# A change to a kernel

A Trainium2 kernel in raw Bass. Each change is traced through the code before it is run; then its result is given, and at the end why.

## The inputs

From the reference program:

~~~python
D_MODEL = 1024
BATCH = 1
SEQ = 512
DEPTH = 2
N_EVEN = (DEPTH + 1) // 2
N_ODD = DEPTH // 2
F32 = jnp.float32
NORM_EPS = 1e-6
D_FF = 2816
CONV_WIDTH = 4
LRU_WIDTH = D_MODEL // 2
LRU_BLOCKS = 8
LRU_BLOCK = LRU_WIDTH // LRU_BLOCKS
LRU_C = 8.0
RWKV_WIDTH = D_MODEL // 2
RWKV_HEADS = 8
RWKV_HEAD_DIM = RWKV_WIDTH // RWKV_HEADS
DECAY_RANK = 64
ICLR_RANK = 64
GATE_RANK = 128
RWKV_GN_EPS = 64e-5
SHIFT_WIDTH = 3 * RWKV_WIDTH + DECAY_RANK + ICLR_RANK + GATE_RANK
AB_IN = 2 * LRU_WIDTH + SHIFT_WIDTH
AB_MIX = LRU_WIDTH + RWKV_WIDTH
DN_HEADS = 8
DN_HEAD_DIM = 128
DN_WIDTH = DN_HEADS * DN_HEAD_DIM
DN_CHUNK = 64
C_IN = 4 * DN_WIDTH + 2 * DN_HEADS
kernel_name = 'hybrid_rglru_rwkv7_gdn_macaron'
~~~

The reference program's inputs, by name, type and shape:

~~~text
x: float32 [1, 512, 1024]
ffn_norm: float32 [2, 2, 1024]
ffn_w_gate: float32 [2, 2, 1024, 2816]
ffn_w_up: float32 [2, 2, 1024, 2816]
ffn_w_down: float32 [2, 2, 2816, 1024]
mix_norm: float32 [2, 1024]
final_norm: float32 [1024]
ab_w_in: float32 [1, 1024, 2816]
lru_conv_w: float32 [1, 4, 512]
lru_conv_b: float32 [1, 512]
lru_gate_a_w: float32 [1, 8, 64, 64]
lru_gate_a_b: float32 [1, 512]
lru_gate_x_w: float32 [1, 8, 64, 64]
lru_gate_x_b: float32 [1, 512]
lru_a_param: float32 [1, 512]
rwkv_mu: float32 [1, 1792]
rwkv_w0: float32 [1, 512]
rwkv_w2: float32 [1, 64, 512]
rwkv_a0: float32 [1, 512]
rwkv_a2: float32 [1, 64, 512]
rwkv_g2: float32 [1, 128, 512]
rwkv_k_k: float32 [1, 512]
rwkv_k_a: float32 [1, 512]
rwkv_r_k: float32 [1, 8, 64]
rwkv_ln_w: float32 [1, 512]
rwkv_ln_b: float32 [1, 512]
ab_w_out: float32 [1, 1024, 1024]
c_w_in: float32 [1, 1024, 4112]
dn_conv_w: float32 [1, 4, 3072]
dn_A_log: float32 [1, 8]
dn_dt_bias: float32 [1, 8]
dn_norm: float32 [1, 128]
c_w_out: float32 [1, 1024, 1024]
~~~

## The kernel

This version passes the check below. Parts that the changes do not touch are left out, as marked.

~~~python
from contextlib import ExitStack, contextmanager
import concourse.bass as bass
import numpy as np
from concourse import mybir
ALU = mybir.AluOpType
ACT = mybir.ActivationFunctionType
F32 = mybir.dt.float32
F32R = mybir.dt.float32r
P = 128
SEQ = 512
D_MODEL = 1024
D_FF = 2816
# ... lines 13 to 15 left out
AB_BLOCKS = 22
# ... lines 17 to 19 left out
CHUNK = 64
NCHUNK = SEQ // CHUNK
TT = SEQ // P
# ... lines 23 to 46 left out
    same = s // CHUNK == t // CHUNK
# ... lines 48 to 55 left out
        self.eng, self.sem, self.base, self.n = eng, sem, 0, 0
# ... lines 57 to 61 left out
    def link(self, ins):
        self.inc(ins)
        self.wait()
class Again:
    def __init__(self, name, sem, base):
        self.name, self.sem, self.base = name, sem, base
# ... lines 68 to 106 left out
def hybrid_trunk_kernel(nc, x, params, const, w_gate, w_up, w_down, ab_in, ab_out, lru_a, lru_x,
                        rwkv_wa, rwkv_g, c_in, c_tail, c_out, out, plan=("ffn0", "ab", "ffn1", "ffn2", "c", "ffn3")):
    units, base = [], {}
    for phase in plan:
        base[phase] = len(units)
# ... lines 112 to 132 left out
    with ExitStack() as ctx:
        arena_words = 53180
        ctx.enter_context(nc.sbuf_tensor("arena", [P, arena_words], F32))
        arena_at = nc.sbuf_base - 4 * arena_words
        def at(name, offset, shape, dtype=F32):
            words = int(np.prod(shape[1:]))
            assert offset + words <= arena_words, name
            return nc.alloc_sbuf_tensor_at(name, list(shape), dtype, offset=arena_at + 4 * offset)
        Q = 4 * SEQ
        X_AT = 0
        H_AT = X_AT + KB * SEQ
        ACT_AT = H_AT + 2 * KB * SEQ
        RAW_AT = ACT_AT + 2 * FB * SEQ
        WS_AT = RAW_AT + RING * UNIT
# ... lines 147 to 150 left out
        PARAM_AT = CONST_AT + NCONST
# ... lines 152 to 163 left out
        PRM = at("PRM", PARAM_AT, [P, NPARAM])
# ... lines 165 to 167 left out
        def half(name):
            i = len(CONSTS) * P + HALVES.index(name) * CHUNK
            return CST[:, i:i + CHUNK].unsqueeze(1).to_broadcast([P, NCHUNK, CHUNK])
# ... lines 171 to 173 left out
        PS = ctx.enter_context(nc.psum_tensor("banks", [P, 8, SEQ], F32))
        BANK = [PS[:, i, :] for i in range(8)]
        GATE, UP, DOWN, SQ = BANK[0:2], BANK[2:4], BANK[4:6], BANK[6]
        def sem(name):
            return ctx.enter_context(nc.semaphore(name))
# ... lines 179 to 183 left out
        unit_done = sem("unit_done")
# ... lines 185 to 197 left out
        def quad(name, at_word):
            return at(name, at_word, [P, 4, SEQ])
# ... lines 200 to 202 left out
        FACTORS = at("FACTORS", ACT_AT + 4 * Q, [P, 7, 4, SEQ])
        CUM, CPRE = quad("CUM", ACT_AT + 6 * Q), FACTORS[:, 0]
        LOW = at("LOW", ACT_AT + 7 * Q, [P, SEQ])
        LW = at("LW", ACT_AT + 7 * Q + 2 * SEQ, [P, 2, 4, P])
        KF, KKSQ = quad("KF", ACT_AT + 8 * Q), quad("KKSQ", ACT_AT + 9 * Q)
        WA2 = at("WA2", ACT_AT + 7 * Q + SEQ, [P, SEQ])
        AL, KN, PINV = quad("AL", ACT_AT + 2 * Q), quad("KN", ACT_AT + 3 * Q), quad("PINV", ACT_AT + 5 * Q)
        T2, BV = quad("T2", ACT_AT + Q), quad("BV", ACT_AT + Q)
        VF, RF = quad("VF", ACT_AT + 9 * Q), FACTORS[:, 6]
# ... lines 212 to 218 stand in the diff
        YA_HI = at("YA_HI", ACT_AT, [P, 4, SEQ], F32R)
        YA_LO = at("YA_LO", ACT_AT + 3 * Q, [P, 4, SEQ], F32R)
        YB_HI = at("YB_HI", ACT_AT + 10 * Q, [P, 4, SEQ], F32R)
        YB_LO = at("YB_LO", ACT_AT + 8 * Q, [P, 4, SEQ], F32R)
        MORE_HI = at("MORE_HI", ACT_AT + 6 * Q, [P, 2, KB * P], F32R)
# ... lines 224 to 229 left out
        MKM = [at(f"MKM{b}", TMP_AT + (2 + b) * SEQ, [P, NCHUNK, CHUNK]) for b in range(2)]
        STAGE = at("STAGE", RAW_AT + 10 * SEQ, [P, 1, SEQ])
        TMPQ = quad("TMPQ", TMP_AT)
        PAD = at("PAD", TMP_AT, [P, 2, 516])
        SPARE_AT = (PARAM_AT + NPARAM + 7) // 8 * 8
# ... lines 235 to 241 stand in the diff
        LRU_SCALE = SMALL[:, 15, :]
        LRU_NSCALE = SMALL[:, 14, :]
# ... lines 244 to 257 left out
        staged, level_begun = sem("staged"), sem("level_begun")
        z_kept, fold_ready = sem("z_kept"), sem("fold_ready")
# ... lines 260 to 264 left out
        cum_ready, exp_ready, kk_sq = sem("cum_ready"), sem("exp_ready"), sem("kk_sq")
        norm_sum_mm, ss_max, inv_norm_ready, bon_in, bon_mm = sem("norm_sum_mm"), sem("ss_max"), sem("inv_norm_ready"), sem("bon_in"), sem("bon_mm")
        bv_ready, fm_ready, tr_mm, tr_read = sem("bv_ready"), sem("fm_ready"), sem("tr_mm"), sem("tr_read")
        mat_mm, mat_ready, xt1_ready = pair_of("mat_mm"), pair_of("mat_ready"), pair_of("xt1_ready")
        x1_turned, token_mm, token_read = pair_of("x1_turned"), pair_of("token_mm"), pair_of("token_read")
# ... lines 270 to 277 stand in the diff
        pool_step = sem("pool_step")
        mixer_done = {"ab": sem("ab_core_done"), "c": sem("c_core_done")}
        UW_ = SEQ
        def c_unit(name, k, n=TT):
            return at(name, ACT_AT + k * UW_, [P, n, P])
# ... lines 283 to 285 left out
        KQV = [[[at(f"KQV{b}{k}{s}", ACT_AT + (8 + 6 * b + 2 * k + s) * UW_, [P, SEQ]) for s in range(2)] for k in range(3)]
               for b in range(2)]
        CS = []
# ... lines 289 to 305 left out
        HALF_BANK = TT * CHUNK
        def two_banks(first, rows=slice(0, P), upper=False):
            return PS[rows, first:first + 2, HALF_BANK * upper:HALF_BANK * (upper + 1)].rearrange("p b (e c) -> p b e c", c=CHUNK)
        def mask_by_head(name):
            return half(name).rearrange("p (b e) c -> p b e c", b=2)
# ... lines 311 to 314 left out
        def row_by_head(row):
            return row.rearrange("p (b e c) -> p b e c", b=2, c=CHUNK)
        def by_head(t, rows=slice(0, P), cols=slice(0, CHUNK)):
            return t[rows, :, cols].rearrange("p (b e) c -> p b e c", b=2)
        def crossed(r):
            return slice(P - r.stop, P - r.start)
        def head_block(first, rows, e, upper=False):
            at_col = HALF_BANK * upper + e % TT * CHUNK
            return PS[rows, first + e // TT, at_col:at_col + CHUNK]
        SQUARES = [c_unit(f"c_SQUARES{s}", 42 + s) for s in range(2)]
        OSQ = [c_unit(f"OSQ{s}", 27 + 10 * s) for s in range(2)]
# ... lines 326 to 331 left out
        TF = at("TF", TMP_AT + 3 * SEQ, [P, SEQ])
        BETA, GSUM = TL[:, 0], TL[:, 17]
        EG, KDEC, CD = TL[:, 4], TL[:, 5], TL[:, 6]
        KSS, LNK, SQK, OSS, OV, RN = (SC[:, k] for k in range(6))
        BR2, QN = (SC[:, 6], SC[:, 7]), (SC[:, 8], SC[:, 9])
# ... lines 337 to 347 stand in the diff
        ]
        spare = iter(after_ab if "ab" in plan else [(k, 0) for k, _ in after_ab])
# ... lines 350 to 440 left out
        def _(pe):
# ... lines 442 to 503 left out
            def chunk_blocks():
# ... lines 505 to 521 stand in the diff
                    pe.wait_ge(z_read, AB_BLOCKS)
                for r, c in chunk_blocks():
                    mm = pe.matmul(head_block(4 * z, r, c), w["TM"][r, c, :], w["XX"][r, c, :], start=True, stop=True)
# ... lines 525 to 531 left out
            def pe_level_u(q, z, l):
                w = INV[z]
                pe.wait_ge(xx_read[z], 5 * q + l)
                pe.sem_inc(level_begun, 1)
                for a, f, c in four_ways:
                    mm = pe.matmul(head_block(4 * z, f, c), w["TM"][a, c, :], w["XX"][a, c, :], start=True, stop=True)
                mm.then_inc(u_mm[z], 1)
            def pe_level_xx(q, z, l):
                w = INV[z]
                pe.wait_ge(iu_ready[z], 5 * q + l + 1)
                pe.wait_ge(xt_turned[z], 4 * q + l)
                pe.sem_inc(level_begun, 1)
                for a, f, c in four_ways:
                    mm = pe.matmul(head_block(4 * z, a, c, upper=True), w["XT"][f, c, :], w["IU"][f, c, :], start=True, stop=True)
                mm.then_inc(xx_mm[z], 1)
# ... lines 547 to 571 left out
            for phase in plan:
# ... lines 573 to 590 left out
                if phase == "ab":
# ... lines 592 to 604 left out
                    for t in range(2, AB_BLOCKS):
# ... lines 606 to 635 left out
                        if t == 20:
                            for b in range(4):
# ... lines 638 to 641 left out
                                pe.matmul(aux_bank(24 + b)[:, :], con("ones_half"), T2[:, b, :],
                                          start=True, stop=True).then_inc(bon_mm, 1)
                    pe.wait_ge(tr_read, 4)
                    pe.wait_ge(fm_ready, 4)
                    def triangle_product(q, z):
# ... lines 647 to 652 stand in the diff
                        elif z:
                            pe.wait_ge(bv_ready, 4)
                        for r, a, c in four_ways:
                            cc = slice(c * CHUNK, (c + 1) * CHUNK)
                            mm = pe.matmul(head_block(4 * z + 2, a, c), AL[r, b, cc], CPRE[r, b, cc], start=True, stop=True)
                        mm.then_inc(mat_mm[z], 1)
                    def key_products(q, z):
                        b = 2 * q + z
                        pe.wait_ge(mat_ready[z], 4 * q + 1)
                        for r, a, c in four_ways:
                            cc = slice(c * CHUNK, (c + 1) * CHUNK)
                            mm = pe.matmul(both_blocks(4 * z + 2, a, c), KF[r, b, cc], FACTORS[r, 0:7:6, b, cc], start=True, stop=True)
                        mm.then_inc(mat_mm[z], 1)
# ... lines 666 to 674 stand in the diff
                        pe.wait_ge(mat_ready[z], 4 * q + 4)
                        for r, a, c in four_ways:
                            cc = slice(c * CHUNK, (c + 1) * CHUNK)
                            pe.matmul(head_block(4 * z + 2, r, c), TKM[z][a, c, :], VT[a, b, cc], start=True, stop=True)
                        for r, a, c in four_ways:
# ... lines 680 to 685 stand in the diff
                            triangle_product(0, 1)
                        if q == 0:
                            key_products(q, 0)
# ... lines 689 to 701 stand in the diff
                        pe_level_u(q, 0, 1)
                        pe_first_xx(q, 1)
                        back_product(q, 1)
# ... lines 705 to 770 stand in the diff
                        pe.matmul(BANK[b][:, :], con("ones_half"), YF[:, b, :], start=True, stop=True).then_inc(mean_mm, 1)
# ... lines 772 to 783 left out
                if phase == "c":
                    n, u0 = norm_of[phase], base[phase]
# ... lines 786 to 1040 left out
        def _(act):
            def split_hi(c, i, done=None, dst=None):
                cols = units[c][1]
                act.wait_ge(w_landed[c % RING], 16 * (c // RING + i + 1))
                if done is not None:
                    act.wait_ge(unit_done, done)
                elif fits(c + 4 * i - SPLIT + 1):
                    act.wait_ge(unit_done, c + 4 * i - SPLIT + 1)
                act.activation(WS[:, 0, c % SPLIT, 0:cols] if dst is None else dst, RAW[:, c % RING, 0:cols], ACT.Copy).then_inc(hi_ready, 1)
# ... lines 1050 to 1072 left out
            def ffn_hi(phase, i, j):
                q = ffn_index[phase] * (FB // 2) + i
                act.wait_ge(prod_ready[j], q + 1)
                act.activation(A[:, 0, 2 * i + j, :], US[:, j, :], ACT.Copy).then_inc(ahi_ready[j], 1)
            def branch_hi(b):
                act.wait_ge(ya_ready, b + 1)
                act.activation(YA_HI[:, b, :], GG[:, b, :], ACT.Copy).then_inc(ya_hi, 1)
# ... lines 1080 to 1085 stand in the diff
                               ACT.Copy).then_inc(xx_read[z], 1)
            def inside_copied(q, z):
                act.wait_ge(token_mm[z], q + 1)
                for k in range(2):
# ... lines 1090 to 1108 stand in the diff
            act.activation(SMALL[:, 0, :], ACC[:, 0:4], ACT.Square)
            split_hi(0, 0)
            for i in range(KB // 2):
                act.wait_ge(x_landed[i], 32 if i == 0 else 16)
                for j in range(2):
                    w = norm_cols[0] + 2 * i + j
                    act.activation(H[:, 0, 2 * i + j, :], X[:, 2 * i + j, :], ACT.Copy,
                                   scale=PRM[:, w:w + 1]).then_inc(hhi_ready[j], 1)
# ... lines 1117 to 1128 left out
            for phase in plan:
# ... lines 1130 to 1176 left out
                if phase == "ab":
# ... lines 1178 to 1193 left out
                    for t in range(1, AB_BLOCKS):
# ... lines 1195 to 1244 left out
                        if t == 15:
# ... lines 1246 to 1248 left out
                            act.activation(CPRE[:, :, :], CPRE[:, :, :], ACT.Exp, scale=-DECAY_C).then_inc(exp_ready, 1)
                        if t == 20:
                            for b in range(4):
                                tokens_copied(VT, b, (6, 2)[b // 2], b % 2 == 1, b // 2 * 2 + 2)
# ... lines 1253 to 1265 stand in the diff
                        act.wait_ge(dev_ready, b + 1)
                        act.activation(TMPQ[:, b, :], DF[:, b, :], ACT.Square).then_inc(out_sq_ready, 1)
# ... lines 1268 to 1275 left out
                if phase == "c":
                    n, u0 = norm_of[phase], base[phase]
# ... lines 1278 to 1280 left out
                    def piece():
# ... lines 1282 to 1285 left out
                        if k == 1 and 0 <= t < 24:
# ... lines 1287 to 1290 left out
                            act.activation(c_place(t)[:, :], PAD[:, t % 2, 3:3 + SEQ], ACT.Copy,
                                           scale=par("dn_conv_w", 72 + C_ORDER[t])).then_inc(c_tap.sem, 1)
# ... lines 1293 to 1365 left out
                                act.activation(C_TTH[r, TT * s:TT * (s + 1), :], CS[s]["TT"][r, :, r], ACT.Copy).then_inc(c_tth.sem, 1)
# ... lines 1367 to 1476 left out
        def _(pool):
# ... lines 1478 to 1499 left out
            def triangle(q, z):
# ... lines 1501 to 1508 left out
                pool.tensor_tensor(w["XT"][:, :, :], w["TM"][:, :, :], half("minus1"), ALU.mult).then_inc(xt1_ready[z], 1)
            def branch(b):
                pool.wait_ge(silu_done, b + 1)
                pool.tensor_tensor(GG[:, b, :], XC[:, b, :], GG[:, b, :], ALU.mult).then_inc(ya_ready, 1)
# ... lines 1513 to 1524 stand in the diff
                    pool.wait_ge(lo_ready, base["ab"] + AB_BLOCKS)
                    pool.wait_ge(fm_ready, 4)
                if q or l > 1:
                    pool.wait_ge(tr_mm, 4 * q + 4 + (l if l > 1 else 0))
                pool.tensor_copy(STAGE[:, 0, :], (KF, AL)[q][:, l, :]).then_inc(staged, 1)
            step = Steps(pool, pool_step)
            squares(0)
            for phase in plan:
# ... lines 1533 to 1558 stand in the diff
                    pool.memset(XTF_C[:, :, :], 0.0).then_inc(c_xtf_zero.sem, 1)
# ... lines 1560 to 1565 left out
                        pool.tensor_tensor(C_TM[:, :, :], C_TM[:, :, :], half("ident"), ALU.subtract).then_inc(c_tm.sem, 1)
# ... lines 1567 to 1588 left out
        def _(vec):
# ... lines 1590 to 1668 left out
            for phase in plan:
# ... lines 1670 to 1725 left out
                if phase == "ab":
# ... lines 1727 to 1833 left out
                    def masked(q, z, k):
# ... lines 1835 to 1838 left out
                        vec.tensor_tensor(by_head(dst), two_banks(4 * z + 2, upper=k == 2), mask_by_head(mask),
                                          ALU.mult).then_inc(mat_ready[z], 1)
# ... lines 1841 to 1849 stand in the diff
                    masked(0, 0, 0)
                    masked(0, 1, 0)
                    vec.wait_ge(silu_done, 4)
                    for q in range(2):
# ... lines 1854 to 1868 left out
                        for l in range(2, 5):
                            level_masked(q, 0, l)
                            if l == 4 and q == 0:
                                masked(1, 0, 0)
# ... lines 1873 to 1905 stand in the diff
                        vec.scalar_tensor_tensor(DF[:, b, :], BANK[b][:, :], -1.0 / CHUNK, YF[:, b, :],
                                                 ALU.mult, ALU.add).then_inc(dev_ready, 1)
                    split_lo(u0 + AB_BLOCKS, 0)
                    split_lo(u0 + AB_BLOCKS + 1, 0)
# ... lines 1910 to 1928 left out
                if phase == "c":
                    n, u0 = norm_of[phase], base[phase]
# ... lines 1931 to 2057 left out
                                ins = vec.scalar_tensor_tensor(CS[s]["TT"][:, j, :], b1[:, c], BR2[p % 2][:, s, j:j + 1],
                                                               CS[s]["DT"][:, j, :], ALU.mult, ALU.mult)
# ... lines 2060 to 2109 left out
                                ins = vec.scalar_tensor_tensor(CS[s]["MT"][:, k, :], con("ident"), CD[:, k + 1, h:h + 1], b2[:, cols[k]],
                                                               ALU.mult, ALU.subtract)
# ... lines 2112 to 2121 left out
                                vec.tensor_tensor(CS[s]["NS"][:, k + 1, :], CS[s]["NS"][:, k + 1, :], b2[:, cols[2 + k]],
                                                  ALU.add).then_inc(c_state.sem, 1)
# ... lines 2124 to 2199 left out
~~~

## The check

Each version is built for the chip and then run in the instruction-level simulator with its race detector on. The run must end, and the outputs must be finite and agree with the reference within bounds. A version can fail by a data race, a semaphore race, a deadlock, NaN or inf, wrong values, a read of memory that it has not written, or a refusal by the build. The simulator fills memory that was never written with NaN and refuses most reads of bytes that still belong to an earlier tile.

## Change 1, to the kernel above

~~~diff
--- before.py
+++ after.py
@@ -212,7 +212,11 @@
         GG, VT = quad("GG", ACT_AT + 3 * Q), quad("VT", ACT_AT + 7 * Q)
         KBT = at("KBT", H_AT, [P, 2, 4, SEQ])
         KT, BT = KBT[:, 0], KBT[:, 1]
-        GT, YI = quad("GT", H_AT + 2 * Q), quad("YI", H_AT + 3 * Q)
+        GW = at("GW", H_AT + 2 * Q, [P, 2, 4, SEQ])
+        GT, WT = GW[:, 0], GW[:, 1]
+        NS, MT = quad("NS", H_AT), quad("MT", ACT_AT + 4 * Q)
+        YI, DIAG = quad("YI", ACT_AT + 8 * Q), quad("DIAG", ACT_AT + 9 * Q)
+        PT, PRIOR_STAGE = quad("PT", WS_AT), at("PRIOR_STAGE", WS_AT + Q, [P, 1, SEQ])
         XTF, MBT = quad("XTF", ACT_AT + 5 * Q), quad("MBT", ACT_AT + 6 * Q)
         SH = at("SH", ACT_AT + 2 * Q, [P, NCHUNK, 4, CHUNK])
         YF, DF = quad("YF", ACT_AT + 8 * Q), quad("DF", ACT_AT + 9 * Q)
@@ -235,7 +239,6 @@
         G2 = at("G2", SPARE_AT, [P, SEQ])
         SMALL = at("SMALL", SPARE_AT + SEQ, [P, 16, 4])
         PEND = at("PEND", SPARE_AT + SEQ + 64, [P, 4, NCHUNK])
-        SDEC = at("SDEC", SPARE_AT + SEQ + 96, [P, 4, CHUNK])
         KEEP = at("KEEP", SPARE_AT + SEQ + 96 + 4 * CHUNK, [P, 14])
         LAST_ROOT, LAST_RSTD, LAST_SUM, ROWS = SMALL[:, 0, :], SMALL[:, 1, :], SMALL[:, 3, :], GATE[0]
         first_sums, first_copied, sums_added, rows_ready = (sem(k) for k in ("first_sums", "first_copied", "sums_added", "rows_ready"))
@@ -270,8 +273,10 @@
         tm_ready, u_mm, iu_ready, xx_mm, xx_read = (pair_of("tm_ready"), pair_of("u_mm"), pair_of("iu_ready"),
                                                     pair_of("xx_mm"), pair_of("xx_read"))
         xt_turned = pair_of("xt_turned")
-        predict_mm, predict_added, solve_mm, solve_read, state_mm, state_ready = (sem("predict_mm"), sem("predict_added"), sem("solve_mm"), sem("solve_read"),
-                                                    sem("state_mm"), sem("state_ready"))
+        prior_staged, prior_mm, prior_read, diag_ready = (sem(k) for k in ("prior_staged", "prior_mm", "prior_read", "diag_ready"))
+        inner_mm, inner_act, inner_vec, m_mm, m_copied, m_pool, m_vec, n_mm, n_read = (sem(k) for k in (
+            "inner_mm", "inner_act", "inner_vec", "m_mm", "m_copied", "m_pool", "m_vec", "n_mm", "n_read"))
+        corr_mm, rf_ready, within_mm, state_mm, state_ready = (sem(k) for k in ("corr_mm", "rf_ready", "within_mm", "state_mm", "state_ready"))
         out_mm, out_read, mean_mm, dev_ready, out_sq_ready, out_sq_mm, decay_ready, g_mm, mixed_ready, mixed_hi, mixed_lo = (
             sem(k) for k in ("out_mm", "out_read", "mean_mm", "dev_ready", "out_sq_ready", "out_sq_mm", "decay_ready", "g_mm",
                              "mixed_ready", "mixed_hi", "mixed_lo"))
@@ -337,11 +342,13 @@
         KEY_SUMS, QUERY_SUMS = SC[:, 10], SC[:, 11]
         after_ab = [
             (z_read, 22), (conv_begun, 4), (conv_ready, 4), (silu_done, 4), (norm_sum_mm, 4), (inv_norm_ready, 1), (small_mm, 8), (decay_ready, 1),
-            (predict_mm, 7), (predict_added, 7), (solve_mm, 8), (solve_read, 8), (state_mm, 14), (state_ready, 7),
+            (prior_staged, 4), (prior_mm, 4), (prior_read, 4), (diag_ready, 2), (inner_mm, 4), (inner_act, 6), (inner_vec, 2),
+            (m_mm, 4), (m_copied, 2), (m_pool, 2), (m_vec, 2), (n_mm, 4), (n_read, 4), (corr_mm, 4), (rf_ready, 4), (within_mm, 4),
+            (state_mm, 6), (state_ready, 6),
             (out_mm, 4), (out_read, 4), (out_sq_mm, 4), (out_sq_ready, 4), (mixed_ready, 4), (mixed_hi, 4), (mixed_lo, 4),
             (pad_zero, 1), (small_weights, 96), (gate_mm, 8), (gate_read, 8), (lru_sq, 1), (lru_u2, 1), (lru_root, 1),
             (ya_ready, 4), (ya_hi, 4), (ya_lo, 4), (z_kept, 14), (p_ready, 14), (low_ready, 2), (low_read, 8), (cum_ready, 2),
-            (exp_ready, 3), (fold_ready, 4), (kk_sq, 4), (ss_max, 4), (bon_in, 4), (bon_mm, 4), (bv_ready, 4), (staged, 6), (level_begun, 34), (fm_ready, 4),
+            (exp_ready, 3), (fold_ready, 2), (kk_sq, 4), (ss_max, 4), (bon_in, 4), (bon_mm, 4), (bv_ready, 4), (staged, 6), (level_begun, 37), (fm_ready, 4),
             (tr_mm, 12), (tr_read, 12), (mean_mm, 4), (dev_ready, 4), (g_mm, 4), (sp_act, 2), (sp_vec, 2),
             *((k, n) for ks, n in ((mat_mm, 6), (mat_ready, 8), (xt1_ready, 2), (x1_turned, 2), (token_mm, 2), (token_read, 4),
                                    (tm_ready, 2), (u_mm, 10), (iu_ready, 10), (xx_mm, 10), (xx_read, 10), (xt_turned, 8)) for k in ks),
@@ -505,17 +512,18 @@
                 return [(slice(h * CHUNK, (h + 1) * CHUNK), c) for c in range(NCHUNK) for h in range(2)]
             lo_half, hi_half = slice(0, CHUNK), slice(CHUNK, P)
             four_ways = [(r, crossed(r) if c >= TT else r, c) for k in range(TT) for c in (k, TT + k) for r in (lo_half, hi_half)]
-            def tokens_turned(first, src, b, upper, across):
+            def tokens_turned(first, src, b, upper, across, done=tr_mm):
                 for r, a, c in four_ways:
                     tr = pe.matmul(head_block(first, a if across else r, c, upper), src[r, b, c * CHUNK:(c + 1) * CHUNK],
                                    con("ident")[r, r], start=True, stop=True)
-                tr.then_inc(tr_mm, 1)
+                tr.then_inc(done, 1)
             def pe_first_u(q, z):
                 w = INV[z]
                 pe.wait_ge(x1_turned[z], q + 1)
                 pe.wait_ge(tm_ready[z], q + 1)
                 if z:
                     pe.wait_ge(tr_read, 4 * q + 5)
+                    pe.wait_ge(prior_read, 1)
                 elif q:
                     pe.wait_ge(xx_read[z], 5)
                 else:
@@ -647,6 +655,7 @@
                         b = 2 * q + z
                         if q and z:
                             pe.wait_ge(token_read[1], 2)
+                            pe.wait_ge(prior_read, 4)
                         elif q:
                             pe.wait_ge(token_read[0], 2)
                             pe.wait_ge(tr_read, 8)
@@ -666,9 +675,9 @@
                     def back_product(q, z):
                         b = 2 * q + z
                         pe.wait_ge(mat_ready[z], 4 * q + 3)
-                        for r, c in chunk_blocks():
+                        for r, a, c in four_ways:
                             cc = slice(c * CHUNK, (c + 1) * CHUNK)
-                            mm = pe.matmul(BANK[4 * z + 2][r, cc], AL[r, b, cc], RF[r, b, cc], start=True, stop=True)
+                            mm = pe.matmul(head_block(4 * z + 2, a, c), AL[r, b, cc], RF[r, b, cc], start=True, stop=True)
                         mm.then_inc(mat_mm[z], 1)
                     def inside(q, z):
                         b = 2 * q + z
@@ -680,6 +689,94 @@
                             cc = slice(c * CHUNK, (c + 1) * CHUNK)
                             mm = pe.matmul(head_block(4 * z + 2, r, c, upper=True), VT[a, b, cc], MKM[z][a, c, :], start=True, stop=True)
                         mm.then_inc(token_mm[z], 1)
+                    def inner(b):
+                        q, z = divmod(b, 2)
+                        pe.wait_ge(xx_read[z], 5 * q + 5)
+                        pe.wait_ge(token_read[z], 2 * q + 2)
+                        if b == 0:
+                            pe.wait_ge(prior_read, 4)
+                            pe.wait_ge(token_read[1], 4)
+                        if b == 1:
+                            pe.wait_ge(m_copied, 1)
+                        for r, a, c in four_ways:
+                            cc = slice(c * CHUNK, (c + 1) * CHUNK)
+                            pe.matmul(head_block((6, 6, 0, 4)[b], a, c), XTF[r, b, cc], GT[r, b, cc], start=True, stop=True)
+                            mm = pe.matmul(head_block((6, 6, 0, 4)[b], a, c, upper=True), XTF[r, b, cc], PT[r, b, cc], start=True, stop=True)
+                        mm.then_inc(inner_mm, 1)
+                    def inner_done(b):
+                        pe.wait_ge(inner_act, (2, 4, 5, 6)[b])
+                        if b >= 2:
+                            pe.wait_ge(inner_vec, b - 1)
+                    def transfer(b):
+                        inner_done(b)
+                        pe.wait_ge(tr_read, 9 + b)
+                        if b >= 2:
+                            pe.wait_ge(n_read, b - 1)
+                        for r, a, c in four_ways:
+                            if 0 < c < NCHUNK - 1:
+                                cc = slice(c * CHUNK, (c + 1) * CHUNK)
+                                mm = pe.matmul(head_block((6, 6, 6, 2)[b], r, c), WT[a, b, cc], BT[a, b, cc], start=True, stop=True)
+                        mm.then_inc(m_mm, 1)
+                    def additions(b):
+                        inner_done(b)
+                        if b == 0:
+                            pe.wait_ge(m_copied, 2)
+                        if b == 1:
+                            pe.wait_ge(tr_read, 12)
+                        for r, a, c in four_ways:
+                            if c < NCHUNK - 1:
+                                cc = slice(c * CHUNK, (c + 1) * CHUNK)
+                                to = head_block((6, 2, 0, 4)[b], r, c)
+                                pe.matmul(to, KT[a, b, cc], VT[a, b, cc], start=True, stop=False)
+                                mm = pe.matmul(to, BT[a, b, cc], GT[a, b, cc], start=False, stop=True)
+                        mm.then_inc(n_mm, 1)
+                    def corrections(b):
+                        if b % 2 == 0:
+                            pe.wait_ge(m_vec, b // 2 + 1)
+                        for r, a, c in four_ways:
+                            if c:
+                                cc = slice(c * CHUNK, (c + 1) * CHUNK)
+                                mm = pe.matmul(head_block((6, 6, 2, 2)[b], r, c, upper=b % 2), WT[a, b, cc], MBT[a, b, cc], start=True, stop=True)
+                        mm.then_inc(corr_mm, 1)
+                    def out_block(b, r, c):
+                        return head_block(4 + b // 2 * 2, r, c, upper=b % 2)
+                    def within(b):
+                        if b == 0:
+                            pe.wait_ge(n_read, 4)
+                        if b == 2:
+                            pe.wait_ge(rf_ready, 2)
+                        for r, a, c in four_ways:
+                            cc = slice(c * CHUNK, (c + 1) * CHUNK)
+                            mm = pe.matmul(out_block(b, r, c), GT[a, b, cc], MBT[a, b, cc], start=True, stop=c == 0)
+                        mm.then_inc(within_mm, 1)
+                    heads_of = [(b, slice(h * CHUNK, (h + 1) * CHUNK)) for b in range(4) for h in range(2)]
+                    def state(c, b, r):
+                        return SH[r, c, b, :] if c > 1 else NS[r, b, 0:CHUNK]
+                    def state_step(c):
+                        cc = slice(c * CHUNK, (c + 1) * CHUNK)
+                        if c > 1:
+                            pe.wait_ge(state_ready, c - 1)
+                        for b, r in heads_of:
+                            mm = pe.matmul(BANK[0][r, b * CHUNK:(b + 1) * CHUNK], MT[r, b, cc], state(c, b, r), start=True, stop=True)
+                        mm.then_inc(state_mm, 1)
+                    def carried(c):
+                        cc = slice(c * CHUNK, (c + 1) * CHUNK)
+                        for b, r in heads_of:
+                            mm = pe.matmul(out_block(b, r, c), state(c, b, r), RF[r, b, cc], start=False, stop=True)
+                            if c == NCHUNK - 1 and r.start:
+                                mm.then_inc(out_mm, 1)
+                    def level_pair(q, l, then=None):
+                        pe_level_u(q, 1, l)
+                        pe_level_xx(q, 0, l)
+                        pe.wait_ge(tr_read, l + 4 * q + 4)
+                        pe.wait_ge(staged, l + 3 * q)
+                        if q == 0:
+                            pe.sem_inc(level_begun, 1)
+                        tokens_turned(2, STAGE, 0, upper=False, across=True)
+                        if then is not None:
+                            transfer(then)
+                        pe_level_u(q, 0, l + 1)
+                        pe_level_xx(q, 1, l)
                     for q in range(2):
                         if q == 0:
                             triangle_product(0, 0)
@@ -689,13 +786,15 @@
                             key_products(q, 1)
                             pe.wait_ge(bv_ready, 2)
                             tokens_turned(4, KF, 0, upper=False, across=True)
+                            pe.wait_ge(prior_staged, 1)
+                            tokens_turned(4, PRIOR_STAGE, 0, upper=True, across=False, done=prior_mm)
                             pe_first_u(q, 0)
                         else:
                             pe_first_u(q, 0)
                             key_products(q, 0)
                             key_products(q, 1)
                             pe.wait_ge(xx_read[1], 5)
-                            tokens_turned(4, AL, 0, upper=False, across=False)
+                            tokens_turned(4, AL, 0, upper=False, across=True)
                         pe_first_xx(q, 0)
                         pe_first_u(q, 1)
                         back_product(q, 0)
@@ -705,66 +804,63 @@
                         inside(q, 0)
                         inside(q, 1)
                         pe.wait_ge(token_read[0], 2 * q + 2)
-                        with pe.Fori(1, 4) as l:
-                            pe_level_u(q, 1, l)
-                            pe_level_xx(q, 0, l)
-                            pe.wait_ge(tr_read, l + 4 * q + 4)
-                            pe.wait_ge(staged, l + 3 * q)
-                            pe.sem_inc(level_begun, 1)
-                            tokens_turned(2, STAGE, 0, upper=False, across=q == 0)
-                            pe_level_u(q, 0, l + 1)
-                            pe_level_xx(q, 1, l)
+                        pe.wait_ge(token_read[1], 2 * q + 2)
                         if q == 0:
+                            with pe.Fori(1, 4) as l:
+                                level_pair(0, l)
+                                pe.wait_ge(prior_staged, l + 1)
+                                pe.wait_ge(prior_read, l)
+                                pe.sem_inc(level_begun, 1)
+                                tokens_turned(6, PRIOR_STAGE, 0, upper=False, across=False, done=prior_mm)
                             triangle_product(1, 0)
+                        else:
+                            level_pair(1, 1)
+                            inner(0)
+                            level_pair(1, 2, then=0)
+                            inner(1)
+                            level_pair(1, 3, then=1)
+                            pe.sem_inc(level_begun, 3)
+                            additions(0)
                         pe_level_u(q, 1, 4)
                         pe_last_xx(q, 0)
                         if q == 0:
                             triangle_product(1, 1)
+                        else:
+                            additions(1)
                         pe_last_xx(q, 1)
-                    heads_of = [(b, slice(h * CHUNK, (h + 1) * CHUNK)) for b in range(4) for h in range(2)]
-                    def outputs(c, blocks):
-                        cc = slice(c * CHUNK, (c + 1) * CHUNK)
-                        for b in blocks:
-                            for r in (slice(0, CHUNK), slice(CHUNK, P)):
-                                mm = pe.matmul(BANK[4 + b][r, cc], GT[r, b, cc], MBT[r, b, cc], start=True, stop=c == 0)
-                            if c:
-                                for r in (slice(0, CHUNK), slice(CHUNK, P)):
-                                    mm = pe.matmul(BANK[4 + b][r, cc], SH[r, c, b, :], RF[r, b, cc], start=False, stop=True)
-                            if c == NCHUNK - 1:
-                                mm.then_inc(out_mm, 1)
-                    for c in range(NCHUNK):
-                        cc = slice(c * CHUNK, (c + 1) * CHUNK)
-                        if c == 0:
-                            for z in range(2):
-                                pe.wait_ge(xx_read[z], 10)
-                                pe.wait_ge(token_read[z], 4)
-                                pe.wait_ge(mat_ready[z], 8)
-                            pe.wait_ge(tr_read, 12)
-                            pe.wait_ge(fold_ready, 4)
-                        else:
-                            pe.wait_ge(state_ready, c)
-                            for b, r in heads_of:
-                                mm = pe.matmul(BANK[0][r, b * CHUNK:(b + 1) * CHUNK], CPRE[r, b, cc], SH[r, c, b, :], start=True, stop=True)
-                            mm.then_inc(predict_mm, 1)
-                        if c < NCHUNK - 1:
-                            for b, r in heads_of:
-                                a = crossed(r) if c >= TT else r
-                                mm = pe.matmul(BANK[1][r, b * CHUNK:(b + 1) * CHUNK], KT[a, b, cc], VT[a, b, cc], start=True, stop=True)
-                            mm.then_inc(state_mm, 1)
-                        if c >= 1:
-                            outputs(c - 1, (0, 1))
-                            pe.wait_ge(predict_added, c)
-                        for b, r in heads_of:
-                            mm = pe.matmul(BANK[2][r, b * CHUNK:(b + 1) * CHUNK], XTF[r, b, cc], GT[r, b, cc], start=True, stop=True)
-                        mm.then_inc(solve_mm, 1)
-                        if c >= 1:
-                            outputs(c - 1, (2, 3))
-                        pe.wait_ge(solve_read, c + 1)
-                        if c < NCHUNK - 1:
-                            for b, r in heads_of:
-                                mm = pe.matmul(BANK[3][r, b * CHUNK:(b + 1) * CHUNK], BT[r, b, cc], GT[r, b, cc], start=True, stop=True)
-                            mm.then_inc(state_mm, 1)
-                    outputs(NCHUNK - 1, range(4))
+                    inner(2)
+                    inner(3)
+                    transfer(2)
+                    transfer(3)
+                    additions(2)
+                    additions(3)
+                    corrections(0)
+                    corrections(1)
+                    pe.wait_ge(n_read, 4)
+                    pe.wait_ge(m_pool, 2)
+                    pe.wait_ge(m_vec, 2)
+                    state_step(1)
+                    corrections(2)
+                    corrections(3)
+                    state_step(2)
+                    within(0)
+                    within(1)
+                    state_step(3)
+                    within(2)
+                    within(3)
+                    state_step(4)
+                    pe.wait_ge(rf_ready, 4)
+                    pe.wait_ge(within_mm, 4)
+                    carried(1)
+                    carried(2)
+                    state_step(5)
+                    carried(3)
+                    carried(4)
+                    state_step(6)
+                    carried(5)
+                    carried(6)
+                    pe.wait_ge(state_ready, 6)
+                    carried(7)
                     pe.wait_ge(low_ready, 2)
                     for b in range(4):
                         pe.wait_ge(out_read, b + 1)
@@ -1080,6 +1176,19 @@
             def tokens_copied(dst, b, first, upper, written):
                 act.wait_ge(tr_mm, written)
                 act.activation(row_by_head(dst[:, b, :]), two_banks(first, upper=upper), ACT.Copy).then_inc(tr_read, 1)
+            def prior_copied(b):
+                act.wait_ge(prior_mm, b + 1)
+                act.activation(row_by_head(PT[:, b, :]), two_banks(6 if b else 4, upper=b == 0), ACT.Copy).then_inc(prior_read, 1)
+            def inner_copied(b, k):
+                act.wait_ge(inner_mm, b + 1)
+                act.activation(GW[:, :, b, k * HALF_BANK:(k + 1) * HALF_BANK], PS[:, (6, 6, 0, 4)[b] + k, :].rearrange("p (u c) -> p u c", u=2),
+                               ACT.Copy, scale=-1.0).then_inc(inner_act, 1)
+            def transfer_copied(b):
+                act.wait_ge(m_mm, b + 1)
+                act.activation(row_by_head(MT[:, b, :]), two_banks(6), ACT.Copy).then_inc(m_copied, 1)
+            def additions_copied(b):
+                act.wait_ge(n_mm, b + 1)
+                act.activation(row_by_head(NS[:, b, :]), two_banks((6, 2, 0, 4)[b]), ACT.Copy).then_inc(n_read, 1)
             def level_copied(q, z, l):
                 act.wait_ge(xx_mm[z], 5 * q + l + 1)
                 act.activation(by_head(INV[z]["XX"]) if l < 4 else row_by_head(XTF[:, 2 * q + z, :]), two_banks(4 * z, upper=True),
@@ -1090,19 +1199,37 @@
                     act.activation(row_by_head((GT, YI)[k][:, 2 * q + z, :]), two_banks(4 * z + 2, upper=k == 1),
                                    ACT.Copy).then_inc(token_read[z], 1)
             def act_inverse(q):
+                if q == 0:
+                    act.wait_ge(prior_mm, 1)
                 tokens_copied((KT, BT)[q], 0, 4, False, 4 * q + 5)
+                if q == 0:
+                    prior_copied(0)
                 level_copied(q, 0, 0)
                 level_copied(q, 1, 0)
+                if q == 0:
+                    act.wait_ge(staged, 1)
                 inside_copied(q, 0)
                 inside_copied(q, 1)
                 for l in range(1, 4):
                     level_copied(q, 0, l)
                     tokens_copied((KT, BT)[q], l, 2, False, 4 * q + 5 + l)
+                    if q == 0:
+                        branch_hi(l - 1)
+                    elif l > 1:
+                        transfer_copied(l - 2)
                     level_copied(q, 1, l)
-                    if q == 0 and l in (1, 2):
-                        branch_hi(2 * l - 2)
-                        branch_hi(2 * l - 1)
+                    if q == 0:
+                        prior_copied(l)
+                    elif l < 3:
+                        inner_copied(l - 1, 0)
+                        inner_copied(l - 1, 1)
+                    else:
+                        additions_copied(0)
+                if q == 0:
+                    branch_hi(3)
                 level_copied(q, 0, 4)
+                if q:
+                    additions_copied(1)
                 level_copied(q, 1, 4)
             step = Steps(act, act_step)
             act.wait_ge(acc_clear, 1)
@@ -1253,13 +1380,13 @@
                     act.wait_ge(unit_done, u0 + AB_BLOCKS)
                     for q in range(2):
                         act_inverse(q)
-                    for c in range(NCHUNK):
-                        act.wait_ge(solve_mm, c + 1)
-                        act.activation(GT[:, :, c * CHUNK:(c + 1) * CHUNK], BANK[2][:, 0:4 * CHUNK].rearrange("p (b v) -> p b v", v=CHUNK),
-                                       ACT.Copy).then_inc(solve_read, 1)
-                        if c in (5, 6):
-                            split_hi(u0 + AB_BLOCKS + c - 5, 0)
-                    act.wait_ge(out_mm, 4)
+                    inner_copied(2, 0)
+                    inner_copied(3, 0)
+                    additions_copied(2)
+                    additions_copied(3)
+                    for m in range(2):
+                        split_hi(u0 + AB_BLOCKS + m, 0)
+                    act.wait_ge(within_mm, 4)
                     for m in (2, 3):
                         split_hi(u0 + AB_BLOCKS + m, 0, done=u0 + AB_BLOCKS, dst=MORE_HI[:, m - 2, :])
                     for b in range(4):
@@ -1513,12 +1640,37 @@
             def branch_lo(b):
                 pool.wait_ge(ya_hi, b + 1)
                 pool.tensor_tensor(YA_LO[:, b, :], GG[:, b, :], YA_HI[:, b, :].bitcast(F32), ALU.subtract).then_inc(ya_lo, 1)
-            def fold(q, t, written):
+            def before_chunk(q, blocks):
+                return PEND[:, q:q + blocks, 0:NCHUNK - 1].unsqueeze(3).to_broadcast([P, blocks, NCHUNK - 1, CHUNK])
+            def query_fold(q):
                 for z in range(2):
-                    pool.wait_ge(mat_mm[z], 3 * q + written)
-                part = t[:, 2 * q:2 * q + 2, CHUNK:SEQ].rearrange("p b (c k) -> p b c k", k=CHUNK)
-                pend = PEND[:, 2 * q:2 * q + 2, 0:NCHUNK - 1].unsqueeze(3).to_broadcast([P, 2, NCHUNK - 1, CHUNK])
-                pool.tensor_tensor(part, part, pend, ALU.mult).then_inc(fold_ready, 1)
+                    pool.wait_ge(mat_mm[z], 3 * q + 3)
+                part = RF[:, 2 * q:2 * q + 2, CHUNK:SEQ].rearrange("p b (c k) -> p b c k", k=CHUNK)
+                pool.tensor_tensor(part, part, before_chunk(2 * q, 2), ALU.mult).then_inc(fold_ready, 1)
+            def prior_fold(b):
+                if b:
+                    pool.wait_ge(prior_mm, b)
+                else:
+                    pool.wait_ge(unit_done, base["ab"] + AB_BLOCKS)
+                    pool.wait_ge(fm_ready, 4)
+                    pool.memset(PRIOR_STAGE[:, 0, 0:CHUNK], 0.0)
+                pool.tensor_tensor(PRIOR_STAGE[:, :, CHUNK:SEQ].rearrange("p b (c k) -> p b c k", k=CHUNK),
+                                   CPRE[:, b:b + 1, CHUNK:SEQ].rearrange("p b (c k) -> p b c k", k=CHUNK),
+                                   before_chunk(b, 1), ALU.mult).then_inc(prior_staged, 1)
+            def diagonals():
+                pool.wait_ge(bv_ready, 4)
+                pool.wait_ge(tr_mm, 4)
+                blocks = DIAG[:, :, :].rearrange("p b (c k) -> p b c k", k=CHUNK)
+                for b in range(4):
+                    pool.memset(blocks[:, b, 0, :], 0.0)
+                    ins = pool.tensor_tensor(blocks[:, b, 1:NCHUNK, :], half("ident")[:, 1:NCHUNK, :],
+                                             PEND[:, b, 0:NCHUNK - 1].unsqueeze(2).to_broadcast([P, NCHUNK - 1, CHUNK]), ALU.mult)
+                    if b % 2:
+                        ins.then_inc(diag_ready, 1)
+            def transfer_kept(b):
+                pool.wait_ge(m_copied, b + 1)
+                pool.wait_ge(diag_ready, 1)
+                pool.tensor_tensor(MT[:, b, :], MT[:, b, :], DIAG[:, b, :], ALU.add).then_inc(m_pool, 1)
             def stage(q, l):
                 if l == 1:
                     pool.wait_ge(hi_ready, base["ab"] + AB_BLOCKS)
@@ -1533,26 +1685,31 @@
                 if phase == "ab":
                     pool.wait_ge(unit_done, base[phase])
                     pool.memset(LW[:, :, :, :], 0.0).then_inc(lw_zero, 1)
+                    prior_fold(0)
                     for z in range(2):
                         triangle(0, z)
                     stage(0, 1)
+                    prior_fold(1)
                     for b in range(4):
                         branch(b)
-                    fold(0, CPRE, 2)
                     stage(0, 2)
+                    prior_fold(2)
                     branch_lo(0)
+                    stage(0, 3)
                     branch_lo(1)
-                    stage(0, 3)
-                    branch_lo(2)
-                    branch_lo(3)
+                    prior_fold(3)
                     for z in range(2):
                         triangle(1, z)
                     stage(1, 1)
-                    fold(0, RF, 3)
-                    fold(1, CPRE, 2)
+                    query_fold(0)
+                    branch_lo(2)
+                    branch_lo(3)
+                    diagonals()
+                    query_fold(1)
                     stage(1, 2)
-                    fold(1, RF, 3)
                     stage(1, 3)
+                    for b in range(2):
+                        transfer_kept(b)
                     pool.wait_ge(g_mm, 4)
                 if phase == "c":
                     pool.wait_ge(unit_done, base[phase])
@@ -1841,9 +1998,8 @@
                     def masked_back(q, z):
                         b = 2 * q + z
                         vec.wait_ge(mat_mm[z], 3 * q + 3)
-                        vec.scalar_tensor_tensor(MBT[:, b, :].rearrange("p (t c) -> p t c", c=CHUNK),
-                                                 BANK[4 * z + 2][:, :].rearrange("p (t c) -> p t c", c=CHUNK), -1.0,
-                                                 half("upper"), ALU.mult, ALU.mult).then_inc(mat_ready[z], 1)
+                        vec.tensor_tensor(row_by_head(MBT[:, b, :]), two_banks(4 * z + 2), mask_by_head("upper"),
+                                          ALU.mult).then_inc(mat_ready[z], 1)
                     def first_turn(q, z):
                         vec.wait_ge(xt1_ready[z], q + 1)
                         turned(z, "XX", "XT").then_inc(x1_turned[z], 1)
@@ -1873,33 +2029,42 @@
                             level_masked(q, 1, l)
                         if q == 0:
                             masked(1, 1, 0)
-                    for s in range(2):
-                        vec.wait_ge(xx_read[s], 10)
-                        vec.wait_ge(token_read[s], 4)
-                    for c in range(NCHUNK):
-                        if c:
-                            g = GT[:, :, c * CHUNK:(c + 1) * CHUNK]
-                            vec.wait_ge(predict_mm, c)
-                            vec.tensor_tensor(g, g, BANK[0][:, 0:4 * CHUNK].rearrange("p (b v) -> p b v", v=CHUNK),
-                                              ALU.add).then_inc(predict_added, 1)
-                        if c < NCHUNK - 1:
-                            kept = BANK[1][:, 0:4 * CHUNK].rearrange("p (b v) -> p b v", v=CHUNK)
-                            if c:
-                                step.link(vec.tensor_tensor(SDEC[:, :, :], SH[:, c, :, :],
-                                                            PEND[:, :, c - 1].unsqueeze(2).to_broadcast([P, 4, CHUNK]), ALU.mult))
-                                vec.wait_ge(state_mm, 2 * c + 1)
-                                step.link(vec.tensor_tensor(SDEC[:, :, :], SDEC[:, :, :], kept, ALU.add))
-                            else:
-                                vec.wait_ge(state_mm, 1)
-                                step.link(vec.tensor_copy(SDEC[:, :, :], kept))
-                            vec.wait_ge(state_mm, 2 * c + 2)
-                            vec.tensor_tensor(SH[:, c + 1, :, :], SDEC[:, :, :],
-                                              BANK[3][:, 0:4 * CHUNK].rearrange("p (b v) -> p b v", v=CHUNK),
-                                              ALU.subtract).then_inc(state_ready, 1)
-                            vec.wait_ge(state_ready, c + 1)
+                    def inner_kept(b):
+                        vec.wait_ge(inner_mm, b + 1)
+                        vec.tensor_scalar(GW[:, :, b, HALF_BANK:SEQ], PS[:, (0, 4)[b - 2] + 1, :].rearrange("p (u c) -> p u c", u=2), -1.0, None,
+                                          ALU.mult).then_inc(inner_vec, 1)
+                    def transfer_kept(b):
+                        vec.wait_ge(m_mm, b + 1)
+                        vec.wait_ge(diag_ready, 2)
+                        vec.tensor_tensor(row_by_head(MT[:, b, :]), two_banks((6, 2)[b - 2]), row_by_head(DIAG[:, b, :]),
+                                          ALU.add).then_inc(m_vec, 1)
+                    def queries_corrected(b):
+                        vec.wait_ge(corr_mm, b // 2 * 2 + 2)
+                        if b == 0:
+                            vec.wait_ge(fold_ready, 2)
+                        vec.tensor_tensor(row_by_head(RF[:, b, :]), two_banks((6, 2)[b // 2], upper=b % 2), row_by_head(RF[:, b, :]),
+                                          ALU.add).then_inc(rf_ready, 1)
+                    def state_added(c):
+                        vec.wait_ge(state_mm, c)
+                        vec.tensor_tensor(SH[:, c + 1, :, :], BANK[0][:, 0:4 * CHUNK].rearrange("p (b v) -> p b v", v=CHUNK),
+                                          NS[:, :, c * CHUNK:(c + 1) * CHUNK], ALU.add).then_inc(state_ready, 1)
+                    inner_kept(2)
+                    inner_kept(3)
+                    transfer_kept(2)
+                    transfer_kept(3)
+                    queries_corrected(0)
+                    state_added(1)
+                    queries_corrected(1)
+                    state_added(2)
+                    queries_corrected(2)
+                    state_added(3)
+                    queries_corrected(3)
+                    for c in range(4, NCHUNK - 1):
+                        state_added(c)
                     for b in range(4):
-                        vec.wait_ge(out_mm, b + 1)
-                        vec.tensor_tensor(YF[:, b, :], BANK[4 + b][:, :], YI[:, b, :], ALU.add).then_inc(out_read, 1)
+                        vec.wait_ge(out_mm, b // 2 * 2 + 2)
+                        vec.tensor_tensor(row_by_head(YF[:, b, :]), two_banks(4 + b // 2 * 2, upper=b % 2), row_by_head(YI[:, b, :]),
+                                          ALU.add).then_inc(out_read, 1)
                     for b in range(4):
                         vec.wait_ge(mean_mm, b + 1)
                         vec.wait_ge(out_read, b + 1)
~~~

### Trace

1. Hunks in order.
- GW (GT, WT) takes H_AT+2Q. NS aliases KT, MT aliases CPRE, YI moves onto KF/YF, and DIAG goes onto VF/DF. PT and PRIOR_STAGE go onto WS.
- SDEC is removed. The predict/solve semaphores go, and prior, inner, m, n, corr and within semaphores arrive. The `after_ab` totals change.
- `tokens_turned` gains `done`. `pe_first_u` and `triangle_product` gain prior_read waits. `back_product` writes crossed head blocks.
- New PE helpers: inner, transfer, additions, corrections, within, state_step, carried. The second inverse loop is unrolled, and the chunk recurrence is rewritten.
- ACT gains matching copies. Pool gains prior folds and diagonals. Vector gains kept/corrected/state adds, and the YF add uses head layout.

2. Does YI on KF destroy live keys? For q=0, YI[:,0] and YI[:,1] replace KF[:,0] and KF[:,1]. ACT has `act.wait_ge(staged, 1)`, which covers Pool's copy of KF[:,1]. `token_mm` follows both key products and the KF 0 turn on PE. For q=1, blocks 2 and 3 were staged before tr_mm 8, which ACT met at l=3. Closed.

3. NS on KT: block b is written after `n_mm` b+1, and `additions(b)` is KT[b]'s last reader. MT on CPRE: block 0 is written after m_mm 1. By then all key products and all four prior folds are past (prior_read 4, waited in `inner(0)`). DIAG waits tr_mm 4 and bv_ready 4, which retire VF. All closed by those lines.

4. PT and PRIOR_STAGE on WS: `prior_fold(0)` waits unit_done at base+22, and ACT waits for the same before `act_inverse`. The next `split_hi` into WS follows `inner_copied(3, 0)`, so inner_mm 4 has retired PT. WS's exact size is in left-out lines.

5. Counts. level_begun for q=0: three trips of 4 level calls + 1 + 1 = 18. For q=1: 12 + 3 = 15. The two `pe_level_u(q,1,4)` add 2, giving 35. The old sum of the same calls was 15+15+2=32 against 34; the other 2 are `pe_level_u(q, 0, 1)`, once for each q, and 35+2=37 matches. Counts agree.

6. Banks 6/7 in q=1: `inner(0)` waits token_read[1] 4 and prior_read 4. `transfer(0)` waits inner_act 2. `inner(1)` waits m_copied 1. `transfer(1)` waits inner_act 4. `additions(0)` waits m_copied 2. `transfer(2)` waits n_read 1. Banks 2/3: `additions(1)` waits tr_read 12 and `transfer(3)` waits n_read 2. Banks 0/1 and 4/5: inner 2 and 3 wait xx_read 10, and additions wait inner_act and inner_vec. `within(0)` waits n_read 4 and `within(2)` waits rf_ready 2. No bank is shared without a wait here.

7. Could ACT and PE block each other? At q=1, l=2, ACT does level 0, tokens, transfer_copied(0), level 1, inner_copied(1). PE issues XX 0, the turn, transfer(0), U 0, XX 1, inner(1). The orders match. At l=3, transfer(1) precedes XX 1, and additions(0) follows, as on ACT. No cycle.

8. Do the signs and crossing hold? inner gives XTF^T GT into rows `a`, copied with scale -1. MBT loses its -1, so GT·MBT keeps its sign, and additions adds BT·GT(negative). BT is now crossed and read with `a`. PT is uncrossed and read with `r`. MT = WT^T BT + DIAG is the right lhsT. The algebra is right.

9. Skipped chunks: transfer omits c=0 and 7, additions omits 7, corrections omits 0, yet all eight chunk blocks are copied. Those columns hold older finite products from earlier matmuls. state_step uses c=1..6, state_added uses 1..6, and carried uses 1..7, so the stale parts are never consumed. NS for c=0 is real. Closed.

10. `additions`: `start=True` then `start=False` on the same `to`, back to back. No other start falls between them, so the second adds. Closed.

11. `within` and `carried`: does the same pairing hold? `within(b)` issues `start=True, stop=c == 0` for every c, and `carried(c)` later issues `start=False` on the same block. `out_block(0, r, c)` for c=0..3 is bank 4, columns c*64. Block 1 uses columns 256+c*64 of that same bank. Over within(0) and within(1), bank 4 sees 8 starts per 64-row half, in c order 0, 4, 1, 5, 2, 6, 3, 7 for each block.

12. The Trainium skill's PSUM page states that a first-flag matmul clears the written bits, not data, over the whole 2 KiB bank on each quadrant written, and that a later matmul without the flag overwrites where the bit is clear. Trace rows 0–63 of bank 4. The start for b=0, c=0 sets columns 0–63. The start for b=0, c=1 clears those and sets 64–127. This continues until the last start, b=1, c=3, leaves only columns 448–511 set. The data of the earlier blocks remains, but their bits are clear.

13. `carried(1)` for b=0 writes columns 64–127 with `start=False`. The bit is clear, so SH/NS^T·RF overwrites the GT·MBT term. The same happens at c=2, and at c=3 for b=0. A middle trip, c=4 on bank 5: bits survive only for b=1, c=7, so it overwrites too. At c=7, b=1 adds while b=0 overwrites. Banks 6/7 repeat this for b=2 and 3.

14. Did the removed code do this? `outputs(c)` put each start and its `start=False` partner for both row halves of a block together, before the next chunk's start in that bank. The new order breaks that property, since all starts of a bank come before any carried product. No memset or identity reload intervenes, and waiting for within_mm 4 does not restore bits.

15. The result: YF for chunks 1–7 loses the within-chunk correction term GT·MBT in nearly all blocks. Values stay finite. YF feeds the mean and group norm, so the error reaches the output, unless the term is tiny. Nothing printed makes it tiny.

16. Weighing: races, counts, aliasing and wait order close in steps 2–10. The fault of steps 11–15 occurs on every schedule, because PE order fixes it. The forecast is finite wrong values, with some doubt left over how the bank-wide clear is followed in the simulator.

Verdict before the run: it gives wrong values (chance of passing: 24 in 100).

### Result

The version failed with a data race.

~~~text
PsumBankConflict: PSUM bank conflict (core 0): PE WRITE(banks) and the earlier PE WRITE(banks) both use PSUM bank 5, partitions 0-31, and nothing orders them: the earlier instruction is PE instruction #2284 and engine PE is only synchronized with PE instructions through #2236. PSUM collision: two Tensor Engine matmuls from different row tiles (stationary operands at SBUF partitions 64 and 0, tiling mode 64x64) write the same PSUM bank quadrant (partitions 0-63 and 0-63) without ordering. The PE array runs different row tiles of one tiling mode concurrently; on trn2 this is NRT error 1004 (PSUM_COLLISION) at 4 or more fp32 columns per matmul and silently wrong sums at 1-2 columns.
Prior Instruction I-2079 :  PE Matmult out=[dt.float32@banks_set+2752:[[4096, 64], [1, 64]]] in=[dt.float32@CST_59_set+135232:[[2112, 64], [1, 64]], dt.float32@KF_72_set+131520:[[2048, 64], [1, 64]]] start_tensor_calc=True stop_tensor_calc=True tile_size=(64, 64) tile_position=(64, 0)  update:S[tr_mm]++1
Current Instruction I-2083 :  PE Matmult out=[dt.float32@banks_set+2816:[[4096, 64], [1, 64]]] in=[dt.float32@CST_59_set:[[2112, 64], [1, 64]], dt.float32@PRIOR_STAGE_90_set+256:[[512, 64], [1, 64]]] start_tensor_calc=True stop_tensor_calc=True tile_size=(64, 64) tile_position=(0, 0) 
~~~

## Trying a fix

The message names two PE writes into bank 5, rows 0-63. The prior one, at 2752, is the last matmul of `tokens_turned(4, KF, 0, upper=False, across=True)`: c=7, stationary rows from 64, crossed to output rows 0-63. It carries the tr_mm increment. The current one, at 2816, is c=4 of the added PRIOR_STAGE turn with `upper=True, across=False`: stationary rows from 0. The added `prior_staged` wait concerns Pool only. The upper half is disjoint columns of the same bank, so PE needs the KF turn's completion. Four earlier turns make that tr_mm 5. Crossing PT instead would break its use by `inner`. The later PRIOR_STAGE turns wait for token_read[1] or prior_read, and `carried` waits for within_mm 4. Steps 11-14 of the trace also hold: `within` must start only once per bank and row half.

~~~diff
--- before.py
+++ after.py
@@ -748,5 +748,5 @@
                         for r, a, c in four_ways:
                             cc = slice(c * CHUNK, (c + 1) * CHUNK)
-                            mm = pe.matmul(out_block(b, r, c), GT[a, b, cc], MBT[a, b, cc], start=True, stop=c == 0)
+                            mm = pe.matmul(out_block(b, r, c), GT[a, b, cc], MBT[a, b, cc], start=b % 2 == 0 and c % TT == 0, stop=c == 0)
                         mm.then_inc(within_mm, 1)
                     heads_of = [(b, slice(h * CHUNK, (h + 1) * CHUNK)) for b in range(4) for h in range(2)]
@@ -788,4 +788,5 @@
                             tokens_turned(4, KF, 0, upper=False, across=True)
                             pe.wait_ge(prior_staged, 1)
+                            pe.wait_ge(tr_mm, 5)
                             tokens_turned(4, PRIOR_STAGE, 0, upper=True, across=False, done=prior_mm)
                             pe_first_u(q, 0)
~~~

Waiting for tr_mm 5 orders the two row tiles. No later turn can raise the count before that wait, and the wait needs only work already issued, so it cannot deadlock. In `within`, the starts at c=0 and c=4 of even blocks clear each bank half once. The remaining products overwrite clear bits and set them, and `carried` then adds. No total changes. The remaining risk is another race or stale read that this early stop hid. Chance of passing: 66 in 100.

The patched version stopped with an error in the simulator.

~~~text
RuntimeError: I-3481: start=False matmul into banks outside an open accumulation group in that PSUM bank (none started, already stopped, or the data belongs to another group): missing start=True?
~~~

### A second try, on top of the first

The race report is gone; the start flag edit fell short. The message wants an open group. The instruction is likely `within`'s c=1: c=0 starts with `stop=c == 0` true, which closes its group, and c=1 then comes with start=False. With the original flags, `carried` would still meet cleared bits in every block whose bank saw a later start. `additions` is sound, its start and partner being adjacent in one block. A repair must add the two products without an interrupted group. Pairing them on PE would mix row tiles in banks 5 and 7. So `within` and `carried` each get start and stop; Vector first adds `within` onto YI into YF, raising rf_ready to 8, and PE waits for 8 before `carried` reuses the banks. The final add then takes chunks 1 to 7 only, because `carried` skips chunk 0.

~~~diff
--- before.py
+++ after.py
@@ -344,5 +344,5 @@
             (z_read, 22), (conv_begun, 4), (conv_ready, 4), (silu_done, 4), (norm_sum_mm, 4), (inv_norm_ready, 1), (small_mm, 8), (decay_ready, 1),
             (prior_staged, 4), (prior_mm, 4), (prior_read, 4), (diag_ready, 2), (inner_mm, 4), (inner_act, 6), (inner_vec, 2),
-            (m_mm, 4), (m_copied, 2), (m_pool, 2), (m_vec, 2), (n_mm, 4), (n_read, 4), (corr_mm, 4), (rf_ready, 4), (within_mm, 4),
+            (m_mm, 4), (m_copied, 2), (m_pool, 2), (m_vec, 2), (n_mm, 4), (n_read, 4), (corr_mm, 4), (rf_ready, 8), (within_mm, 4),
             (state_mm, 6), (state_ready, 6),
             (out_mm, 4), (out_read, 4), (out_sq_mm, 4), (out_sq_ready, 4), (mixed_ready, 4), (mixed_hi, 4), (mixed_lo, 4),
@@ -748,5 +748,5 @@
                         for r, a, c in four_ways:
                             cc = slice(c * CHUNK, (c + 1) * CHUNK)
-                            mm = pe.matmul(out_block(b, r, c), GT[a, b, cc], MBT[a, b, cc], start=b % 2 == 0 and c % TT == 0, stop=c == 0)
+                            mm = pe.matmul(out_block(b, r, c), GT[a, b, cc], MBT[a, b, cc], start=True, stop=True)
                         mm.then_inc(within_mm, 1)
                     heads_of = [(b, slice(h * CHUNK, (h + 1) * CHUNK)) for b in range(4) for h in range(2)]
@@ -763,5 +763,5 @@
                         cc = slice(c * CHUNK, (c + 1) * CHUNK)
                         for b, r in heads_of:
-                            mm = pe.matmul(out_block(b, r, c), state(c, b, r), RF[r, b, cc], start=False, stop=True)
+                            mm = pe.matmul(out_block(b, r, c), state(c, b, r), RF[r, b, cc], start=True, stop=True)
                             if c == NCHUNK - 1 and r.start:
                                 mm.then_inc(out_mm, 1)
@@ -851,5 +851,5 @@
                     within(3)
                     state_step(4)
-                    pe.wait_ge(rf_ready, 4)
+                    pe.wait_ge(rf_ready, 8)
                     pe.wait_ge(within_mm, 4)
                     carried(1)
@@ -2061,10 +2061,17 @@
                     state_added(3)
                     queries_corrected(3)
+                    for b in range(4):
+                        vec.wait_ge(within_mm, b // 2 * 2 + 2)
+                        vec.tensor_tensor(row_by_head(YF[:, b, :]), two_banks(4 + b // 2 * 2, upper=b % 2), row_by_head(YI[:, b, :]),
+                                          ALU.add).then_inc(rf_ready, 1)
                     for c in range(4, NCHUNK - 1):
                         state_added(c)
                     for b in range(4):
                         vec.wait_ge(out_mm, b // 2 * 2 + 2)
-                        vec.tensor_tensor(row_by_head(YF[:, b, :]), two_banks(4 + b // 2 * 2, upper=b % 2), row_by_head(YI[:, b, :]),
-                                          ALU.add).then_inc(out_read, 1)
+                        bank, col = 4 + b // 2 * 2, HALF_BANK * (b % 2)
+                        vec.tensor_tensor(YF[:, b, CHUNK:HALF_BANK], PS[:, bank, col + CHUNK:col + HALF_BANK],
+                                          YF[:, b, CHUNK:HALF_BANK], ALU.add)
+                        vec.tensor_tensor(YF[:, b, HALF_BANK:SEQ], PS[:, bank + 1, col:col + HALF_BANK],
+                                          YF[:, b, HALF_BANK:SEQ], ALU.add).then_inc(out_read, 1)
                     for b in range(4):
                         vec.wait_ge(mean_mm, b + 1)
~~~

No product of this stage but those of `additions` now needs an open group. The rf_ready total of 8 is four corrections plus four adds. Vector's adds need within_mm 4, which PE reaches with rf_ready 2 and before it waits for 8, so no cycle arises. The final adds follow out_mm, which PE raises only after rf_ready 8, so YF is settled. A later hidden race or bound remains the risk. Chance of passing: 74 in 100.

The patched version passed the check.

The run confirms that both messages are gone. The patch cures both faults, though the patched version was not run on a chip. It gives up accumulating `carried` onto `within` in PSUM: Vector issues twelve adds here where the change had four, and `carried` waits for four of them. The group message rests on the simulator's own rule. On trn2 a stop has no observable effect, and the first try's starts come before every other product in their bank and row half, so by the written-bits rule those flags would already have added on a chip. Splitting the groups was done for the simulator; that too was not tried on a chip. The hunks were not run singly. The first try says that steps 11-14 hold, but step 11's "c order 0, 4, 1, 5" is wrong: bank 4 gets only c=0 to 3.

## Why change 1 failed

The rule stands in the race message and on the Trainium skill's PSUM page: different row tiles of one tiling mode must not write one bank and quadrant unordered. With 64 fp32 columns per matmul, the page reports error 1004 on a chip, so a chip is harmed. In the old kernel the KF turn was followed by `pe_first_u(q, 0)` in banks 0 and 1. The z=1 call waited on `tr_read` before it wrote banks 4 and 5.

The second fault has its own rule, from the same page: a start clears the written bits of the whole bank on the quadrants written, and a product without it overwrites where the bit is clear. The simulator also asks that such a product fall in an open group. The old `outputs` kept each start and its partner together.

The trace in hindsight. Step 6's last sentence, "No bank is shared without a wait here", is false for the change as a whole: the step listed banks 4/5 only from `inner` 2 and 3 onward and never visited the new PRIOR_STAGE turn in q=0. It looked for readers still holding a bank and did not compare row tiles between PE writes. Step 8 noted crossed against uncrossed layouts, but used this only for the algebra.

Printed code showed it: `a if across else r` with `crossed(r) if c >= TT else r` gives opposite row tiles in bank 5 for the two adjacent calls. Step 16's claim that races close in steps 2–10 falls with it.

The flag fault of steps 11–15 agrees with the skill page's bank-wide clear, apart from the c order in step 11. The race hid it, and the change's own flags were never run with the race cured. The first try's flags drew the group message. The patched version has no start=False product in `within` or `carried`.

To carry over. When a change puts PE matmuls into a bank that earlier PE matmuls wrote, compare the stationary operands' start partitions per bank and quadrant. Where the row tiles differ within one tiling mode, look for an explicit drain or a wait that the earlier matmuls' completion precedes, for example on their own semaphore or on that of an instruction that itself waited for them. A wait on another engine's staging may not give this, and disjoint columns do not help. Where a start and its accumulating partner are moved apart, check every start and stop between them in that bank and quadrant.
